# A change to a kernel

A Trainium2 kernel in Tile. Each change is traced through the code before it is run; then its result is given, and at the end why.

## The inputs

From the reference program:

~~~python
D_MODEL = 1024
BATCH = 1
SEQ = 256
DEPTH = 2
HEAD_DIM = 64
ATTN_SCALE = HEAD_DIM ** -0.5
ROPE_THETA = 10000.0
Q_BLOCK = 128
NEG_INF = -1e30
NORM_EPS = 1e-6
A_HEADS = D_MODEL // (4 * HEAD_DIM)
A_KV_HEADS = max(1, A_HEADS // 2)
A_WINDOW = 128
B_HEADS = D_MODEL // (4 * HEAD_DIM)
B_KV_HEADS = 1
CMP_STRIDE = 16
CMP_LEN = 2 * CMP_STRIDE
CMP_HIDDEN = 4 * HEAD_DIM
SLC_LEN = 64
SLC_TOPK = 16
NSA_WINDOW = 512
SLC_FORCED_SCORE = 1e9
C_HEAD_DIM = 128
C_HEADS = D_MODEL // (2 * C_HEAD_DIM)
CONV_WIDTH = 4
GDN_CHUNK = 64
D_FF_RAW = -(-8 * D_MODEL // 3)
D_FF = -(-D_FF_RAW // 256) * 256
A_Q = A_HEADS * HEAD_DIM
A_KV = A_KV_HEADS * HEAD_DIM
B_Q = B_HEADS * HEAD_DIM
B_KV = B_KV_HEADS * HEAD_DIM
B_GATES = 3 * B_HEADS
C_QK = C_HEADS * C_HEAD_DIM
MIX_WIDTH = A_Q + B_Q + C_QK
IN_SPLITS = (A_Q, A_KV, A_KV, B_Q, B_KV, B_KV, B_KV, B_KV, B_KV, B_KV, B_GATES, 3 * C_QK, C_QK, C_HEADS, C_HEADS)
IN_WIDTH = sum(IN_SPLITS)
DEPTH_2 = 1
N_MEM = 256
CHUNK = 128
def setup_inputs(seed=0):
    out = dict(first_inputs(seed))
    for name, value in second_inputs(seed + 1).items():
        if name != "x":
            out[name + "_2"] = value
    return out
def setup_inputs(seed=0):
    import zlib
    import numpy as np
    out = dict(_drawn_inputs(seed))
    spreads = {}
    factors = {'ada_b': 2.738,
     'attn_sinks': 8.0,
     'cmp_k_w1': 3.826,
     'cmp_k_w2': 3.483,
     'cmp_pe_k': 8.0,
     'cmp_pe_v': 4.766,
     'gdn_A_log': 3.168,
     'ffn1_norm_2': 5.863,
     'mix_norm_2': 2.848,
     'sgu_ln_g_2': 8.0,
     'sgu_ln_b_2': 8.0,
     'out_norm_a_2': 5.605,
     'out_norm_b_2': 5.472,
     'cross_norm_2': 8.0,
     'mem_norm_2': 8.0,
     'ffn2_norm_2': 8.0,
     'final_norm_2': 2.754}
    for name, (base, spread) in spreads.items():
        noise = np.random.default_rng([zlib.crc32(name.encode()), seed]).standard_normal(out[name].shape)
        drawn = base * np.exp(spread * noise) if base else spread * noise
        out[name] = jnp.asarray(drawn.astype(out[name].dtype))
    for name, factor in factors.items():
        out[name] = (out[name] * factor).astype(out[name].dtype)
    return out
~~~

## The kernel

This version passes the check below. Parts that the changes do not touch are left out, as marked.

~~~python
import math
from collections import OrderedDict
import numpy as np
import concourse.bass as bass
import concourse.tile as tile
from concourse import mybir
F32 = mybir.dt.float32
F32R = mybir.dt.float32r
I32 = mybir.dt.int32
AF = mybir.ActivationFunctionType
OP = mybir.AluOpType
AX = mybir.AxisListType
PSUM = bass.MemoryType.PSUM
D = 1024
S = 256
L = 2
FF = 2816
NF = FF // 128
EPS = 1e-6
LN_EPS = 1e-5
NEG = -1e30
CHUNK_COLS = 1104
A_HEAD_ORDER = (0, 2, 1, 3)
# ... lines 24 to 42 left out
WIN = _win_groups()
# ... lines 44 to 80 left out
    off = 0
# ... lines 82 to 86 left out
PLAN, WBIG = _plan()
def _pack_weights(inputs):
    big = np.empty(WBIG, np.float32)
    for k, (off, n, spec) in PLAN.items():
# ... lines 91 to 110 left out
    def __init__(self):
        self.at, self.n = {}, 0
    def add(self, name, n):
        self.at[name] = (self.n, n)
        self.n += n
COLS = _Cols()
# ... lines 117 to 122 left out
ROWS = _Cols()
# ... lines 124 to 126 left out
ROWS_N = ROWS.n
CONST = _Cols()
# ... lines 129 to 134 left out
    def put(name, a):
        o, n = CONST.at[name]
        out[:, o:o + n] = np.asarray(a, np.float32).reshape(128, n)
# ... lines 138 to 144 left out
    cc, ss = np.zeros((128, 2, 64)), np.zeros((128, 2, 64))
# ... lines 146 to 167 left out
        off = (r // (2 * b) == c // (2 * b)) & (r // b % 2 == 0) & (c // b % 2 == 1)
# ... lines 169 to 172 left out
    def dil(dist):
        n = ((dist >= 0) & (dist <= 128)).astype(int)
        n = n + ((dist >= 0) & (dist % 4 == 0)) + ((dist >= 0) & (dist % 16 == 0))
        return np.where(n > 0, np.log(np.maximum(n, 1)), NEG)
# ... lines 177 to 183 left out
    def put(name, a):
        o, n = COLS.at[name]
        cols[:, o:o + n] = a.reshape(128, n)
# ... lines 187 to 222 left out
MARKS = None
def drain(a):
    for _ in a:
        pass
def merge(a, b):
    live = [a, b]
    while live:
        for g in list(live):
            if next(g, live) is live:
                live.remove(g)
class Net:
    def __init__(self, tc, ins, out):
        self.tc, self.nc, self.ins, self.out = tc, tc.nc, ins, out
        self.uid = 0
        self.pre = {}
    def xk(self, m):
        return self.x[:, m]
    def x2(self, b):
        return self.x[:, 2 * b:2 * b + 2].rearrange("p a t -> p (a t)")
    def name(self, n):
        self.uid += 1
        return f"{n}_{self.uid}"
    def halt(self, stop):
        self.n_done = getattr(self, "n_done", 0) + 1
        return self.n_done >= stop
    def mark(self, l):
        if MARKS is not None:
            MARKS.append((self.nc.next_id(), l))
    def bank(self, tag, bufs):
        return self.psum.tile([128, 512], F32, tag=self.name("pst"), name=self.name("ps" + tag))
    def ps(self):
        return self.bank("b", 4)
    def pi(self):
        return self.bank("i", 2)
    def pw(self):
        return self.bank("w", 2)
    def slot(self, n, width, dt, tag, bufs):
        nm = self.name(n)
        return self.work.tile([128, width], dt, tag=nm, name=nm)
    def g4(self, n="g4"):
        return self.slot(n, 1024, F32, "s4", self.n4)
    def g2(self, n="g2", dt=F32):
        return self.slot(n, 512, dt, "s2", self.n2)
    def c2(self, n="c2"):
        return self.slot(n, 512, F32, "c2", self.nc2)
    def g1(self, n="g1", dt=F32):
        nm = self.name(n)
        return self.common.tile([128, 256], dt, tag=nm, name=nm)
    def col(self, w, n="col", bufs=2):
        nm = self.name(n)
        return self.common.tile([128, w], F32, name=nm, tag=nm)
    def cc(self, name):
        o, n = CONST.at[name]
        return self.consts[:, o:o + n]
    def pc(self, name):
        o, n = COLS.at[name]
        return self.colt[:, o:o + n]
    def pr(self, name):
        o, n = ROWS.at[name]
        return self.rowt[:, o:o + n]
    def fetch(self, key, tag="raw", bufs=5):
        off, n, _ = PLAN[key]
        cols = CHUNK_COLS if tag == "raw" else 1024
        raw = self.raw.tile([128, cols], F32, tag=tag, name=self.name("raw"), bufs=bufs)
        w = self.ins["wbig"]
        self.nc.sync.dma_start(raw[:, :n], bass.AP(tensor=w.tensor, offset=w.offset + off, ap=[[n, 128], [1, n]]))
        return raw[:, :n]
    def ahead(self, keys):
        for k in keys:
            self.pre[k] = self.weight(k)
    def weight(self, key):
        if key in self.pre:
            return self.pre.pop(key)
        r = self.fetch(key)
        n = PLAN[key][1]
        hi = self.hl.tile([128, CHUNK_COLS], F32R, tag="hi", name=self.name("hi"))
        lo = self.hl.tile([128, CHUNK_COLS], F32R, tag="lo", name=self.name("lo"))
        self.nc.scalar.activation(hi[:, :n], r, AF.Copy)
        self.nc.vector.tensor_tensor(lo[:, :n], r, hi[:, :n].bitcast(F32), op=OP.subtract)
        return hi[:, :n], lo[:, :n]
    def mm(self, out, lhsT, rhs, start=True, stop=True):
        self.nc.tensor.matmul(out, lhsT, rhs, start=start, stop=stop)
    def mm3(self, out, l, r, start, stop):
        self.mm(out, l[0], r[0], start, False)
        self.mm(out, l[0], r[1], False, False)
        self.mm(out, l[1], r[0], False, stop)
    def tr(self, out, in_):
        self.nc.tensor.transpose(out, in_, self.cc("ident"))
    def b3(self, a, n):
        return a[:, None, :].to_broadcast([128, n, a.shape[1]])
    def bc(self, a, n):
        return a[:, :, None].to_broadcast([128, a.shape[1], n])
    def rstd(self, dst, src, n, scale, eps):
        self.nc.vector.tensor_scalar(dst, src, scale, eps, op0=OP.mult, op1=OP.add)
        self.nc.gpsimd.tensor_tensor(dst, dst, self.mhalf[:, :n], op=OP.pow)
    def row_rstd(self, halves, outs):
        n = len(halves)
        ss, r = self.col(2, "ss"), self.col(1, "rs")
        for i, (a, o) in enumerate(zip(halves, outs)):
            self.nc.scalar.activation(o, a, AF.Square, accum_out=ss[:, i:i + 1])
        if n == 2:
            self.nc.vector.tensor_tensor(ss[:, 0:1], ss[:, 0:1], ss[:, 1:2], op=OP.add)
        self.rstd(r, ss[:, 0:1], 1, 1.0 / (512 * n), EPS)
        return r
    def normed(self, halves, outs):
        r = self.row_rstd(halves, outs)
        for a, o in zip(halves, outs):
            self.nc.vector.tensor_scalar(o, a, r, None, op0=OP.mult)
    def split(self, src, hi, lo):
        self.nc.scalar.activation(hi, src, AF.Copy)
        self.nc.vector.tensor_tensor(lo, src, hi.bitcast(F32), op=OP.subtract)
    def to_hT(self, xn, scale, hi, lo, kcs):
        nc = self.nc
        banks = [self.ps() for _ in range(len(kcs) // 2)]
        for t in range(2):
            for i, kc in enumerate(kcs):
                o = (i % 2) * 256 + t * 128
                c = kc % 4 * 128
                self.tr(banks[i // 2][:, o:o + 128], xn[t][kc // 4][:, c:c + 128])
        for i, kc in enumerate(kcs):
            p, s = banks[i // 2][:, (i % 2) * 256:(i % 2) * 256 + 256], scale[:, kc:kc + 1]
            nc.scalar.activation(hi(kc), p, AF.Copy, scale=s)
            nc.vector.scalar_tensor_tensor(lo(kc), p, s, hi(kc).bitcast(F32), op0=OP.mult, op1=OP.subtract)
    def square(self, b, gain=None, x=None):
        sq = self.c2("sq2")
        if gain is None:
            self.nc.scalar.activation(sq, self.x2(b) if x is None else x, AF.Square)
        else:
            for j in range(2):
                m = 2 * b + j
                self.nc.scalar.activation(sq[:, j * 256:j * 256 + 256], self.xk(m), AF.Square, scale=gain[:, m:m + 1])
        if b == 3:
            return [sq[:, :256], sq[:, 256:]]
        s = self.g1("sqs")
        self.nc.vector.tensor_tensor(s, sq[:, :256], sq[:, 256:], op=OP.add)
        return [s]
    def sums(self, sq):
        p = self.pi()
        for i, s in enumerate(sq):
            for t in range(2):
                self.mm(p[:, t:t + 1], s[:, t * 128:t * 128 + 128], self.cc("one")[:, 0:1], i == 0 and t == 0,
                        i == len(sq) - 1 and t == 1)
        return p[:, :2]
    def spread(self, r):
        p = self.pi()
        for t in range(2):
            self.mm(p[:, t * 128:t * 128 + 128], r[:, t:t + 1].to_broadcast([128, 128]), self.cc("ident"))
        return p[:, :256]
    def token_rstd(self, sq):
        r = self.col(2, "trs")
        self.rstd(r, self.sums(sq), 2, 1.0 / D, EPS)
        return r
    def norm_block(self, m, R, scale, shift, hi, lo):
        v, act = self.nc.vector, self.nc.scalar
        t = self.g1("hv")
        v.scalar_tensor_tensor(t, self.xk(m), scale[:, m:m + 1], R, op0=OP.mult, op1=OP.mult)
        if shift is None:
            self.split(t, hi(m), lo(m))
        else:
            b = shift[:, m:m + 1]
            act.activation(hi(m), t, AF.Identity, bias=b)
            v.scalar_tensor_tensor(lo(m), t, b, hi(m).bitcast(F32), op0=OP.add, op1=OP.subtract)
    def scaled(self, m, scale, hi, lo, x=None):
        s = scale[:, m:m + 1]
        x = self.xk(m) if x is None else x
        self.nc.scalar.activation(hi(m), x, AF.Copy, scale=s)
        self.nc.vector.scalar_tensor_tensor(lo(m), x, s, hi(m).bitcast(F32), op0=OP.mult, op1=OP.subtract)
    def new_hT(self):
        t = [self.hpool.tile([128, 8, 256], F32R, tag=n, name=self.name(n)) for n in ("hhi", "hlo")]
        return [lambda kc, a=a: a[:, kc] for a in t]
    def pairs(self, n=4):
        t = [[self.common.tile([128, 512], F32R, tag="oT", name=self.name("oT"), bufs=8) for _ in range(2)] for _ in range(n)]
        return [lambda kc, w=w: t[kc // 2][w][:, (kc % 2) * 256:(kc % 2) * 256 + 256] for w in range(2)], t
    def norm_hT(self, sq, scale, shift=None, dst=None):
        self.mark("norm")
        hi, lo = dst or self.new_hT()
        R = self.spread(self.token_rstd(sq))
        for m in range(8):
            self.norm_block(m, R, scale, shift, hi, lo)
        return hi, lo
    def ws(self, keys, hT, turns=False):
        p = self.pw()
        n = len(keys)
        w = [[a.rearrange("p (k c) -> p k c", k=8) for a in self.weight(key)] for key in keys] if turns else None
        order = [(j, kc) for kc in range(8) for j in range(n)] if turns else [(j, kc) for j in range(n) for kc in range(8)]
        for j, kc in order:
            if not turns and kc == 0:
                w = {j: [a.rearrange("p (k c) -> p k c", k=8) for a in self.weight(keys[j])]}
            o = p[:, j * 256:j * 256 + 256]
            if turns:
                first, last = (j, kc) == order[0], (j, kc) == order[-1]
            else:
                first, last = kc == 0, kc == 7
            self.mm3(o, (w[j][0][:, kc], w[j][1][:, kc]), (hT[0](kc), hT[1](kc)), first, last)
        return p
    def tok(self, keys, hT, outs):
        n = 8 // len(keys)
        for i, key in enumerate(keys):
            wh, wl = (a.rearrange("p (k c) -> p k c", k=n) for a in self.weight(key))
            for t in range(2):
                ts = slice(t * 128, t * 128 + 128)
                for k in range(n):
                    kc = n * i + k
                    self.mm3(outs[t], (hT[0](kc)[:, ts], hT[1](kc)[:, ts]), (wh[:, k], wl[:, k]), kc == 0, kc == 7)
    def accs(self):
        return [self.ps() for _ in range(4)]
    def into(self, accs, m, l, w, first, last):
        o = accs[m // 2][:, (m % 2) * 256:(m % 2) * 256 + 256]
        ms = slice(m * 128, m * 128 + 128)
        self.mm3(o, (w[0][:, ms], w[1][:, ms]), l, first and m % 2 == 0, last and m % 2 == 1)
    def rows(self, accs, t, l, w, first, last):
        ts = slice(t * 128, t * 128 + 128)
        for h in range(2):
            hs = slice(h * 512, h * 512 + 512)
            self.mm3(accs[t][h], (l[0][:, ts], l[1][:, ts]), (w[0][:, hs], w[1][:, hs]), first, last)
    def project(self, name, l, oT, accs, after=(), late=2):
        key = lambda j: (name, l, j) if l is not None else (name, j)
        self.mark("proj")
        for j in range(8 - late):
            w = self.weight(key(j))
            for m in range(8):
                self.into(accs, m, (oT[0](j), oT[1](j)), w, j == 0, False)
        ws = [self.weight(key(j)) for j in range(8 - late, 8)]
        self.ahead(after)
        for b in range(4):
            for i, w in enumerate(ws):
                j = 8 - late + i
                for m in (2 * b, 2 * b + 1):
                    self.into(accs, m, (oT[0](j), oT[1](j)), w, False, j == 7)
    def setup(self):
        nc, ins = self.nc, self.ins
        self.mark("pre")
        self.consts = self.fix.tile([128, CONST.n], F32, name="constt")
        self.colt = self.fix.tile([128, COLS.n], F32, name="colt")
        self.rowt = self.fix.tile([128, ROWS_N], F32, name="rowt")
        self.x = self.fix.tile([128, 8, S], F32, name="xres")
        self.mhalf = self.fix.tile([128, 8], F32, name="mhalf")
        self.crow = self.fix.tile([128, D], F32, name="crow")
        nc.sync.dma_start(self.colt, ins["cols"])
        nc.sync.dma_start(self.consts[:, :256], ins["consts"][:, :256])
        nc.vector.memset(self.mhalf, -0.5)
        r = ins["c"]
        nc.sync.dma_start(self.crow, bass.AP(tensor=r.tensor, offset=r.offset, ap=[[0, 128], [1, D]]))
        nc.scalar.activation(self.crow, self.crow, AF.Silu)
        self.mod = {}
    def setup2(self):
        nc, ins = self.nc, self.ins
        nc.sync.dma_start(self.consts[:, 256:], ins["consts"][:, 256:])
        r = ins["rows"]
        nc.sync.dma_start(self.rowt, bass.AP(tensor=r.tensor, offset=r.offset, ap=[[0, 128], [1, ROWS_N]]))
    def ada(self, l, js):
        nc = self.nc
        self.mark("ada")
        if l not in self.mod:
            self.mod[l] = self.fix.tile([128, 48], F32, name=f"mod{l}")
        m = self.mod[l]
        for j in js:
            w = self.fetch(("ada", l, j), "side", 2)
            self.nc.vector.tensor_tensor_reduce(w, w, self.crow, 1.0, 0.0, OP.mult, OP.add, m[:, j:j + 1])
    def ada_bias(self, l, j0, j1):
        m = self.mod[l][:, j0:j1]
        self.nc.vector.tensor_tensor(m, m, self.pc(("ada_b", l))[:, j0:j1], op=OP.add)
    def mod_scale(self, l, norm, which):
        s = self.col(8, "msc")
        self.nc.vector.scalar_tensor_tensor(s, self.mod[l][:, 8 * which:8 * which + 8], 1.0, self.pc((norm, l)),
                                            op0=OP.add, op1=OP.mult)
        return s
    def residual(self, accs, gate=None, factor=None, scale=None, gain=None):
        v = self.nc.vector
        self.mark("resid")
        hT = self.new_hT() if scale is not None else None
        out, out2 = [], []
        for b in range(4):
            if gate is not None:
                for m in (2 * b, 2 * b + 1):
                    a = accs[b][:, (m % 2) * 256:(m % 2) * 256 + 256]
                    v.scalar_tensor_tensor(self.xk(m), a, gate[:, m:m + 1], self.xk(m), op0=OP.mult, op1=OP.add)
            elif factor is not None:
                v.scalar_tensor_tensor(self.x2(b), accs[b], factor, self.x2(b), op0=OP.mult, op1=OP.add)
            else:
                v.tensor_tensor(self.x2(b), accs[b], self.x2(b), op=OP.add)
            if scale is not None:
                for m in (2 * b, 2 * b + 1):
                    self.scaled(m, scale, *hT)
            else:
                out += self.square(b)
        if scale is not None:
            for b in range(4):
                out += self.square(b)
                if gain is not None:
                    out2 += self.square(b, gain)
        res = [out] + ([out2] if gain is not None else [])
        return (res, hT) if scale is not None else out
    def spread_sb(self, r):
        R = self.common.tile([128, 256], F32, tag="R", name=self.name("R"), bufs=1)
        self.nc.scalar.activation(R, self.spread(r), AF.Copy)
        return R
    def ffn(self, b, hT, side=None, R=None, after=()):
        nc = self.nc
        self.mark("ffn")
        accs = self.accs()
        p = self.ws([("gate", b, 0), ("up", b, 0)], hT, True)
        late = []
        for f in range(NF):
            a, hi, lo = self.g1("fa"), self.g1("fhi", F32R), self.g1("flo", F32R)
            if R is not None:
                s = self.c2("gu")
                nc.vector.tensor_tensor(s.rearrange("p (a t) -> p a t", a=2), p.rearrange("p (a t) -> p a t", a=2),
                                        self.b3(R, 2), op=OP.mult)
                p = s
            nc.scalar.activation(a, p[:, :256], AF.Silu)
            nc.vector.tensor_tensor(a, p[:, 256:], a, op=OP.mult)
            self.split(a, hi, lo)
            if f + 1 < NF:
                p = self.ws([("gate", b, f + 1), ("up", b, f + 1)], hT)
            w = self.weight(("dn", b, f))
            if f < NF - 2:
                for m in range(8):
                    self.into(accs, m, (hi, lo), w, f == 0, False)
            else:
                late.append(((hi, lo), w))
            if side is not None:
                side(f)
                self.mark("ffn")
        self.ahead(after)
        for k in range(4):
            for i, (l, w) in enumerate(late):
                for m in (2 * k, 2 * k + 1):
                    self.into(accs, m, l, w, False, i == 1)
        return accs
    def sigmoid_cols(self, dst, src):
        nc = self.nc
        nc.scalar.activation(dst, src, AF.Exp, scale=-1.0)
        nc.vector.tensor_scalar(dst, dst, 1.0, None, op0=OP.add)
        nc.vector.reciprocal(dst, dst)
# ... lines 558 to 573 left out
    def mixer(self, l, hT, after=()):
        nc, cc = self.nc, self.cc
        v, act = nc.vector, nc.scalar
        self.mark("m.tok")
        vt = self.work.tile([128, 2, 276], F32, tag="vt", name=self.name("vt"))
# ... lines 579 to 610 left out
        G = []
# ... lines 612 to 619 left out
        cmp = {}
# ... lines 621 to 623 left out
        hi, oT = self.pairs()
        self.attention(l, hT, vt, gates, kcf, vcmp, oT)
        accs = self.accs()
        self.mark("m.z")
        for g, w in enumerate(G):
            z = self.c2("z")
            p = self.ws([("win", l, ("z", 2 * g + j), 0) for j in range(2)], hT)
            act.activation(z, p, AF.Silu)
            p = self.pi()
            for i in range(2):
                for c in range(2):
                    o = (2 * c + i) * 128
                    self.tr(p[:, i * 256 + c * 128:i * 256 + c * 128 + 128], w["oc"][:, o:o + 128])
            o = self.c2("of")
            v.scalar_tensor_tensor(o, p, self.pc(("gdn_norm", l)), z, op0=OP.mult, op1=OP.mult)
            self.split(o, *oT[2 + g])
        if l == 0:
            self.ada(0, range(16, 40))
            self.ada_bias(0, 16, 40)
        self.project("wout", l, hi, accs, after)
        return accs
    def head(self, l, hT, g, i, w, dT, eg, egr, beta):
        nc, cc = self.nc, self.cc
        v, act = nc.vector, nc.scalar
        h = 2 * g + i
        self.mark("m.qkv")
        cw = self.pc(("conv", l))
        qkv = self.work.tile([128, 3, 256], F32, tag="qkv", name=self.name("qkv"))
        for j in range(3):
            f = 3 * h + j
            p = self.ws([("win", l, ("qkv", f), 0)], hT)[:, :256]
            y = self.g1("conv")
            act.activation(y, p, AF.Copy, scale=cw[:, 4 * f + 3:4 * f + 4])
            for tap in (2, 1, 0):
                d = 3 - tap
                v.scalar_tensor_tensor(y[:, d:], p[:, :256 - d], cw[:, 4 * f + tap:4 * f + tap + 1], y[:, d:],
                                       op0=OP.mult, op1=OP.add)
            act.activation(qkv[:, j], y, AF.Silu)
            yield
            self.mark("m.qkv")
        self.mark("m.ss")
        sq = self.c2("sq")
        act.activation(sq, qkv[:, 0:2].rearrange("p a b -> p (a b)"), AF.Square)
        p = self.ps()
        for c in range(2):
            for j in range(2):
                o = j * 256 + c * 128
                self.mm(p[:, 2 * c + j:2 * c + j + 1], sq[:, o:o + 128], cc("one")[:, 0:1])
        ssx = self.col(4, "ssx")
        rr = w["rr"].rearrange("p (c j i) -> p c j i", c=2, j=2)[:, :, :, i]
        cj = lambda a: a.rearrange("p (c j) -> p c j", c=2)
        v.tensor_scalar(ssx, p[:, :4], EPS, None, op0=OP.add)
        nc.gpsimd.tensor_tensor(rr, cj(ssx), cj(self.mhalf[:, :4]), op=OP.pow)
        rinv = self.col(2, "rinv")
        nb = w["nb"].rearrange("p (c i) -> p c i", c=2)[:, :, i]
        v.tensor_tensor(rinv, cj(ssx)[:, :, 1], rr[:, :, 1], op=OP.mult)
        v.tensor_tensor(nb, rr[:, :, 1], rr[:, :, 1], op=OP.mult)
        v.tensor_tensor(nb, nb, beta.rearrange("p (c h) -> p c h", c=2)[:, :, h], op=OP.mult)
        yield
        self.mark("m.trans")
        blk = lambda a: a.rearrange("p (c i t) -> p c i t", c=2, i=2)[:, :, i]
        p = self.ps()
        for part in range(2):
            for c in range(2):
                o = (2 * part + c) * 128
                self.tr(p[:, o:o + 128], qkv[:, 2 - part, c * 128:c * 128 + 128])
        p4 = p.rearrange("p (a c t) -> p a c t", a=2, c=2)
        v.tensor_tensor(blk(w["vr"]), p4[:, 0], self.bc(rinv, 128), op=OP.mult)
        v.tensor_tensor(blk(w["kd"]), p4[:, 1],
                        eg.rearrange("p (c h) -> p c h", c=2)[:, :, h][:, :, None].to_broadcast([128, 2, 128]), op=OP.mult)
        v.tensor_tensor(w["qd"][:, i * 128:i * 128 + 128], qkv[:, 0, 128:256], egr[:, h * 128:h * 128 + 128], op=OP.mult)
        self.mark("m.KK")
        p = self.ps()
        for c in range(2):
            cs = slice(c * 128, c * 128 + 128)
            self.mm(p[:, c * 256:c * 256 + 256].rearrange("p (j t) -> p j t", j=2), qkv[:, 1, cs], qkv[:, 0:2, cs])
        pv = p.rearrange("p (c j t) -> p c j t", c=2, j=2)
        v.tensor_tensor(blk(w["qk"]), pv[:, :, 0], blk(dT), op=OP.mult)
        for c in range(2):
            v.scalar_tensor_tensor(blk(w["N"])[:, c], pv[:, c, 1], nb[:, c:c + 1], blk(dT)[:, c], op0=OP.mult, op1=OP.mult)
        yield
    def inverse(self, w):
# ... lines 706 to 710 left out
        N, X, E = w["N"], self.c2("X"), self.c2("E")
        v.tensor_tensor(u4(X), u4(N), self.b3(self.cc("lev"), 4), op=OP.mult)
        v.tensor_tensor(u4(X), u4(X), self.b3(self.cc("ident"), 4), op=OP.add)
# ... lines 714 to 783 left out
    def compress(self, l, hT, out):
        nc, cc = self.nc, self.cc
# ... lines 786 to 789 left out
        for b in range(2):
            xpe = self.g2("xpe")
            xv.append(xpe.rearrange("p (l i) -> p l i", l=16))
            nc.gpsimd.memset(xpe, 0.0)
            src = bass.AP(tensor=p.tensor, offset=p.offset + 16 * b, ap=[p.ap[0], [1, 16], [16, 15]])
            v.tensor_tensor(xv[b][:, :, 0:15], src, self.bc(self.pc(("pe", l))[:, 16 * b:16 * b + 16], 15), op=OP.add)
        yield
        self.mark("m.cmp")
        ph = [self.ps() for _ in range(2)]
        for j in range(8):
            w = self.fetch(("cmp1", l, j), "side", 2).rearrange("p (l c) -> p l c", l=4)
            for i in range(4):
                ll = 4 * j + i
                g = ll % 4
                for kv in range(2):
                    ks = slice(64 * kv, 64 * kv + 64)
                    nc.tensor.matmul(ph[kv][32 * g:32 * g + 32, :256], xv[ll // 16][ks, ll % 16, :], w[ks, i, :], start=ll < 4,
                                     stop=ll >= 28, tile_position=(64 * kv, 32 * g))
            if j % 2:
                yield
                self.mark("m.cmp")
        hs = self.g2("hs")
        for kv in range(2):
# ... lines 813 to 816 left out
        hT1, hv, kcf, vcmp = (self.work.tile([128] + s, F32, tag=n, name=self.name(n)) for n, s in
# ... lines 818 to 834 left out
    def masked(self, out, src, mask, mx):
        self.nc.vector.tensor_tensor_reduce(out, src, mask, 1.0, -3.0e38, OP.add, OP.max, mx)
    def attention(self, l, hT, vt, gates, kcf, vcmp, oT):
        nc, cc = self.nc, self.cc
        v, act = nc.vector, nc.scalar
        self.mark("m.rope")
        C = cc("ropec").rearrange("p (t d) -> p t d", t=2)
        Sn = cc("ropes").rearrange("p (t a d) -> p t a d", t=2, a=2)
        rot, raw = [], None
# ... lines 844 to 863 left out
        def fm(srcs, scale, n):
            p = self.ps()
            for j, s in enumerate(srcs):
                for t in range(2):
                    self.tr(p[:, j * 256 + t * 128:j * 256 + t * 128 + 128], s(t))
            o = self.g2(n)
            act.activation(o, p, AF.Copy, scale=scale)
            return o.rearrange("p (j t) -> p j t", j=2)
# ... lines 872 to 892 left out
        sc = self.work.tile([128, 2, 4, 16], F32, tag="sc", name=self.name("sc"))
        pc = self.work.tile([128, 2, 4, 32], F32, tag="pcm", name=self.name("pcm"))
# ... lines 895 to 917 left out
        PA = []
# ... lines 919 to 967 left out
        PB = {}
# ... lines 969 to 1016 left out
                o = (2 * (h % 2) + br) * 128
                self.mm(po[rows, oc + 128:oc + 256], vt[:, 1, vs], k1[:, o:o + 128], False, br == 1)
        self.split(po, *oT[1])
    def row_bcast(self, name, n, off=0):
        r = self.ins[name]
        t = self.g2("row")
        self.nc.sync.dma_start(t[:, :n], bass.AP(tensor=r.tensor, offset=r.offset + off, ap=[[0, 128], [1, n]]))
        return t
    def mem_load(self):
        self.mem = [self.c2("mem") for _ in range(4)]
        for b in range(4):
            self.nc.sync.dma_start(self.mem[b].rearrange("p (a t) -> p a t", a=2), self.ins["mem"][:, 2 * b:2 * b + 2])
    def mem_kv(self):
        nc = self.nc
        self.memk = self.dram.tile([128, 2048], F32, name="memk")
        self.memv = self.dram.tile([128, 2048], F32, name="memv")
        mT, _ = self.pairs()
        for m in range(8):
            self.scaled(m, self.pc("mem_norm_2"), *mT, x=self.mem[m // 2][:, (m % 2) * 256:(m % 2) * 256 + 256])
        r = self.token_rstd([s for b in range(4) for s in self.square(b, x=self.mem[b])])
        R = self.spread_sb(r)
        for b in range(4):
            nc.sync.dma_start(self.x[:, 2 * b:2 * b + 2], self.ins["x"][:, 2 * b:2 * b + 2])
        self.mark("mem")
        for j in range(4):
            p = self.ws([("wk", 2 * j), ("wk", 2 * j + 1)], mT, j == 0)
            k = self.g2("memk")
            nc.vector.tensor_tensor(k.rearrange("p (a t) -> p a t", a=2), p.rearrange("p (a t) -> p a t", a=2),
                                    self.b3(R, 2), op=OP.mult)
            nc.sync.dma_start(self.memk[:, 512 * j:512 * j + 512], k)
        accs = [[self.ps() for _ in range(2)] for _ in range(2)]
        for j in range(8):
            w = self.weight(("wv", j))
            for t in range(2):
                self.rows(accs, t, (mT[0](j), mT[1](j)), w, j == 0, j == 7)
        for t in range(2):
            for h in range(2):
                k = self.g2("memv")
                nc.scalar.activation(k, accs[t][h], AF.Copy, scale=r[:, t:t + 1])
                o = t * 1024 + h * 512
                nc.sync.dma_start(self.memv[:, o:o + 512], k)
    def angles(self):
        nc = self.nc
        v = nc.vector
        self.mark("angles")
        pi = self.work.tile([128, 2], I32, tag="posi", name="posi")
        nc.sync.dma_start(pi, self.ins["pos"])
        pf, ang = self.col(2, "pf"), self.col(16, "ang")
        v.tensor_copy(pf, pi)
        v.tensor_tensor(ang.rearrange("p (t f) -> p t f", t=2), self.b3(self.cc("freq"), 2), self.bc(pf, 8), op=OP.mult)
        c1 = 6.28125
        c2 = float((np.array([2 * math.pi - c1], np.float32).view(np.uint32) & np.uint32(0xFFFFF000)).view(np.float32)[0])
        c3 = 2 * math.pi - c1 - c2
        out = []
        for shift in (0.25, 0.0):
            n, r = self.col(16, "rn"), self.col(16, "rr2")
            magic = 12582912.0
            v.tensor_scalar(n, ang, 1.0 / (2 * math.pi), shift, op0=OP.mult, op1=OP.add)
            v.tensor_scalar(n, n, magic, None, op0=OP.add)
            v.tensor_scalar(n, n, magic, None, op0=OP.subtract)
            for c in (c1, c2, c3):
                v.scalar_tensor_tensor(r, n, -c, ang if c == c1 else r, op0=OP.mult, op1=OP.add)
            if shift:
                v.tensor_scalar(r, r, math.pi / 2, None, op0=OP.add)
            v.tensor_scalar(r, r, 3.1415925, -3.1415925, op0=OP.min, op1=OP.max)
            nc.scalar.activation(r, r, AF.Sin)
            out.append(r.rearrange("p (t f) -> p t f", t=2))
        return out
    def mixer2(self, hT, r, cs, sn, after=()):
        nc, cc = self.nc, self.cc
        v, act = nc.vector, nc.scalar
        self.mark("2.gelu")
        lng, lnb = self.row_bcast("lng", 512), self.row_bcast("lnb", 512)
        wsg = self.g4("wsg")
        nc.sync.dma_start(wsg.rearrange("p (g i) -> p g i", g=8), self.ins["sguw"])
        w8 = wsg.rearrange("p (g i) -> p g i", g=8)
        v.tensor_tensor(w8, w8, self.b3(cc("upper"), 8), op=OP.mult)
        def proj(n):
            ps = [self.pw() for _ in range(2)]
            self.tok([("win2", n, h) for h in range(4)], hT, ps)
            return ps
        vg, u = self.g4("vg"), self.g4("u")
# ... lines 1099 to 1136 left out
        for which in range(2):
# ... lines 1138 to 1141 left out
            for t in range(2):
                h8 = x[:, t * 512:t * 512 + 512].rearrange("p (h d) -> p h d", h=8)
                x1, x2 = h8[:, :, 0:8], h8[:, :, 8:16]
                tm = [self.work.tile([128, 8, 8], F32, tag="rot2", name=self.name("rot2")) for _ in range(4)]
# ... lines 1146 to 1167 left out
        P = {}
# ... lines 1169 to 1206 left out
        self.to_hT(y, self.pc("out_norm"), yT[0], yT[1], range(0, 4))
        self.to_hT(y, self.pc("out_norm"), yT[0], yT[1], range(4, 8))
        accs = self.accs()
        self.project("wout2", None, yT, accs, after)
        return accs
    def cross(self, hT, r, after=()):
        nc = self.nc
        v, act = nc.vector, nc.scalar
        self.mark("cross")
        memk, memv = [self.g2("mk") for _ in range(4)], [self.g4("mv") for _ in range(2)]
        for h in range(4):
            nc.sync.dma_start(memk[h], self.memk[:, 512 * h:512 * h + 512])
        for t in range(2):
            nc.sync.dma_start(memv[t], self.memv[:, 1024 * t:1024 * t + 1024])
        oh, oT = self.pairs()
        for h in range(4):
            p = self.ws([("wq", 2 * h), ("wq", 2 * h + 1)], hT, h == 0)
            q = self.g2("xq")
            act.activation(q, p, AF.Copy, scale=1.0 / 16)
            p = self.ps()
            for t in range(2):
                for c in range(2):
                    self.mm(p[:, t * 256:t * 256 + 256], q[:, c * 256 + t * 128:c * 256 + t * 128 + 128],
                            memk[h][:, c * 256:c * 256 + 256], c == 0, c == 1)
            s = self.g2("xs")
            mx, sm = self.col(2, "xm"), self.col(2, "xsm")
# ... lines 1233 to 1254 left out
        accs = self.accs()
        self.project("wo", None, oh, accs, after)
        return accs
    def run(self, ctx, stop=99):
        from contextlib import ExitStack
        tc, nc = self.tc, self.nc
        pool = lambda n, b, c=ctx, **k: c.enter_context(tc.tile_pool(name=n, bufs=b, **k))
        self.fix = pool("fix", 1)
        self.common = pool("common", None)
        self.raw = pool("raw", 5)
# ... lines 1265 to 1271 left out
        def finish(unused=None):
            for t in range(2):
                for k in range(2):
                    p = self.ps()
                    for j in range(4):
                        self.tr(p[:, j * 128:j * 128 + 128], self.xk(4 * k + j)[:, t * 128:t * 128 + 128])
                    o = self.c2("out")
                    nc.scalar.activation(o, p, AF.Copy)
                    nc.sync.dma_start(self.out[t * 128:t * 128 + 128, k * 512:k * 512 + 512], o)
        with ExitStack() as c1:
            self.work = pool("work1", None, c1)
            self.pools.append(self.work)
            self.nc2, self.n2 = 17, 13
            self.mem_load()
            self.mem_kv()
            self.setup2()
            self.ada(0, range(0, 16))
            self.ada_bias(0, 0, 16)
            sq = [s for b in range(4) for s in self.square(b)]
            first = lambda b: [("gate", b, 0), ("up", b, 0)]
            for l in range(L):
                hT = self.norm_hT(sq, self.mod_scale(l, "norm_mix", 1), self.mod[l][:, 0:8])
                sq = self.residual(self.mixer(l, hT, first(l)), gate=self.mod[l][:, 16:24])
                if self.halt(stop): return finish()
                hT = self.norm_hT(sq, self.mod_scale(l, "norm_ffn", 4), self.mod[l][:, 24:32])
                def side(f):
                    if l == 0:
                        js = [(0, 40 + f)] if f < 8 else [(1, j) for j in range(48) if j * 14 // 48 == f - 8]
                        for q, j in js:
                            self.ada(q, [j])
                accs = self.ffn(l, hT, side, after=[("win", 1, "tok", i) for i in range(2)] if l == 0 else first(2))
                if l == 0:
                    self.ada_bias(0, 40, 48)
                    self.ada_bias(1, 0, 48)
                    sq = self.residual(accs, gate=self.mod[l][:, 40:48])
                if self.halt(stop): return finish(self.residual(accs, gate=self.mod[l][:, 40:48]) if l else None)
            g12 = self.col(8, "g12", 1)
            nc.vector.tensor_tensor(g12, self.pc("fin1"), self.pc("ffn1_norm_2"), op=OP.mult)
            sq, hT = self.residual(accs, gate=self.mod[1][:, 40:48], scale=g12, gain=self.pc("fin1"))
        with ExitStack() as c2:
            self.work = pool("work2", None, c2)
# ... lines 1313 to 1323 left out
            R = self.spread(r)
            for m in range(8):
                v.scalar_tensor_tensor(self.xk(m), self.xk(m), self.pc("fin1")[:, m:m + 1], R, op0=OP.mult, op1=OP.mult)
            cs, sn = self.angles()
            accs = self.ffn(2, hT, R=R2, after=[("win2", 1, h) for h in range(2)])
            (sq,), hT = self.residual(accs, factor=0.5, scale=self.pc("mix_norm_2"))
            if self.halt(stop): return finish()
            accs = self.mixer2(hT, self.token_rstd(sq), cs, sn, [("wq", 0), ("wq", 1)])
            (sq,), hT = self.residual(accs, scale=self.pc("cross_norm_2"))
            if self.halt(stop): return finish()
            accs = self.cross(hT, self.token_rstd(sq), first(3))
            (sq,), hT = self.residual(accs, scale=self.pc("ffn2_norm_2"))
            if self.halt(stop): return finish()
            R = self.spread_sb(self.token_rstd(sq))
            diag = self.g4("diag").rearrange("p (m c) -> p m c", m=8)
            for m in range(8):
                v.tensor_scalar(diag[:, m], self.cc("ident"), self.pc("fin2")[:, m:m + 1], None, op0=OP.mult)
            sq = self.residual(self.ffn(3, hT, R=R), factor=0.5)
            if self.halt(stop): return finish()
            self.mark("fin")
            banks = {(t, k): (self.pw() if k else self.ps()) for t in range(2) for k in range(2)}
            for k in range(2):
                for j in range(4):
                    for t in range(2):
                        self.mm(banks[t, k][:, j * 128:j * 128 + 128], self.xk(4 * k + j)[:, t * 128:t * 128 + 128], diag[:, 4 * k + j])
            r = self.token_rstd(sq)
            for t in range(2):
                for k in range(2):
# ... lines 1352 to 1356 left out
                    nc.sync.dma_start(self.out[t * 128:t * 128 + 128, k * 512:k * 512 + 512], o)
def build(tc, ins, out, stop=99):
    from contextlib import ExitStack
    with ExitStack() as ctx:
        net = Net(tc, ins, out)
        net.run(ctx, stop)
_OUT = (1, S, D)
def kernel(**inputs):
# ... lines 1365 to 1368 left out
    arrays, ins = {}, {}
    for name, a in packed.items():
        arrays[f"in_{name}_dram"] = a
        ins[name] = nc.dram_tensor(f"in_{name}_dram", a.shape, mybir.dt.from_np(a.dtype), kind="ExternalInput").ap()
    out = nc.dram_tensor("out_0_dram", (S, D), F32, kind="ExternalOutput").ap()
# ... lines 1374 to 1378 left out
~~~

## The check

Each version is built for the chip and then run in the instruction-level simulator with its race detector on. The run must end, and the outputs must be finite and agree with the reference within bounds. A version can fail by a data race, a semaphore race, a deadlock, NaN or inf, wrong values, a read of memory that it has not written, or a refusal by the build. The simulator fills memory that was never written with NaN and refuses most reads of bytes that still belong to an earlier tile. Tile gives a tile its slot at its first write; tiles of one tag take their slots in the order in which the code first writes them, while other ready work may be reordered; a deadlock over slots is found when the kernel is built. The race detector takes semaphore waits and drains, with what follows from them, as order. Queue order serves between TensorE's matmuls and transposes, except in the row-tile case below; on another engine it does not order a compute instruction's write after an earlier compute instruction's read, whatever the distance. It also counts as data races, when nothing orders them, two engines on one PSUM bank and 32-partition quadrant, reads included; two matmuls from different row tiles of one tiling mode into one bank and quadrant; and two Pool instructions in which different Q7 cores both read or both write the same 16 partitions, the cores being counted from each operand's start partition. A wait on an engine's compute instruction covers its earlier compute instructions. Most reads of SBUF or PSUM bytes last written under another tensor's name are refused, padding included.

## Change 1, to the kernel above

~~~diff
--- before.py
+++ after.py
@@ -235,6 +235,8 @@
         self.tc, self.nc, self.ins, self.out = tc, tc.nc, ins, out
         self.uid = 0
         self.pre = {}
+        self.ada_jobs, self.ada_rate, self.ada_due, self.ada_last = [], 0.0, 0.0, None
+        self.load_last = None
     def xk(self, m):
         return self.x[:, m]
     def x2(self, b):
@@ -285,8 +287,15 @@
         cols = CHUNK_COLS if tag == "raw" else 1024
         raw = self.raw.tile([128, cols], F32, tag=tag, name=self.name("raw"), bufs=bufs)
         w = self.ins["wbig"]
-        self.nc.sync.dma_start(raw[:, :n], bass.AP(tensor=w.tensor, offset=w.offset + off, ap=[[n, 128], [1, n]]))
+        d = self.nc.sync.dma_start(raw[:, :n], bass.AP(tensor=w.tensor, offset=w.offset + off, ap=[[n, 128], [1, n]]))
+        if key[0] != "cmp1":
+            if self.load_last is not None:
+                self.order(d, self.load_last)
+            self.load_last = d
         return raw[:, :n]
+    def order(self, later, earlier):
+        self.tc.add_manual_dep(later.ins, earlier.ins.name,
+                               mybir.DependencyInfo(mybir.DependencyClass.NoSync, mybir.DependencyReason.DATA), reason="order")
     def ahead(self, keys):
         for k in keys:
             self.pre[k] = self.weight(k)
@@ -298,8 +307,19 @@
         hi = self.hl.tile([128, CHUNK_COLS], F32R, tag="hi", name=self.name("hi"))
         lo = self.hl.tile([128, CHUNK_COLS], F32R, tag="lo", name=self.name("lo"))
         self.nc.scalar.activation(hi[:, :n], r, AF.Copy)
-        self.nc.vector.tensor_tensor(lo[:, :n], r, hi[:, :n].bitcast(F32), op=OP.subtract)
+        d = self.nc.vector.tensor_tensor(lo[:, :n], r, hi[:, :n].bitcast(F32), op=OP.subtract)
+        self.split_last = d
+        if self.ada_last is not None:
+            self.order(d, self.ada_last)
+            self.ada_last = None
+        self.ada_due += self.ada_rate
+        while self.ada_due >= 1 and self.ada_jobs:
+            self.ada(*self.ada_jobs.pop(0))
+            self.ada_due -= 1
         return hi[:, :n], lo[:, :n]
+    def ada_spread(self, jobs, weights):
+        assert not self.ada_jobs
+        self.ada_jobs, self.ada_rate, self.ada_due = list(jobs), len(jobs) / weights, 0.999
     def mm(self, out, lhsT, rhs, start=True, stop=True):
         self.nc.tensor.matmul(out, lhsT, rhs, start=start, stop=stop)
     def mm3(self, out, l, r, start, stop):
@@ -452,33 +472,29 @@
     def setup(self):
         nc, ins = self.nc, self.ins
         self.mark("pre")
-        self.consts = self.fix.tile([128, CONST.n], F32, name="constt")
+        self.consts = self.fix.tile([128, CONST.n + D], F32, name="constt")
         self.colt = self.fix.tile([128, COLS.n], F32, name="colt")
         self.rowt = self.fix.tile([128, ROWS_N], F32, name="rowt")
         self.x = self.fix.tile([128, 8, S], F32, name="xres")
         self.mhalf = self.fix.tile([128, 8], F32, name="mhalf")
-        self.crow = self.fix.tile([128, D], F32, name="crow")
+        self.crow = self.consts[:, CONST.n:]
         nc.sync.dma_start(self.colt, ins["cols"])
         nc.sync.dma_start(self.consts[:, :256], ins["consts"][:, :256])
         nc.vector.memset(self.mhalf, -0.5)
         r = ins["c"]
         nc.sync.dma_start(self.crow, bass.AP(tensor=r.tensor, offset=r.offset, ap=[[0, 128], [1, D]]))
         nc.scalar.activation(self.crow, self.crow, AF.Silu)
-        self.mod = {}
+        self.mod = [self.fix.tile([128, 48], F32, name=f"mod{l}") for l in range(L)]
     def setup2(self):
         nc, ins = self.nc, self.ins
-        nc.sync.dma_start(self.consts[:, 256:], ins["consts"][:, 256:])
+        nc.sync.dma_start(self.consts[:, 256:CONST.n], ins["consts"][:, 256:])
         r = ins["rows"]
         nc.sync.dma_start(self.rowt, bass.AP(tensor=r.tensor, offset=r.offset, ap=[[0, 128], [1, ROWS_N]]))
-    def ada(self, l, js):
-        nc = self.nc
+    def ada(self, l, j):
         self.mark("ada")
-        if l not in self.mod:
-            self.mod[l] = self.fix.tile([128, 48], F32, name=f"mod{l}")
         m = self.mod[l]
-        for j in js:
-            w = self.fetch(("ada", l, j), "side", 2)
-            self.nc.vector.tensor_tensor_reduce(w, w, self.crow, 1.0, 0.0, OP.mult, OP.add, m[:, j:j + 1])
+        w = self.fetch(("ada", l, j), "side", 2)
+        self.ada_last = self.nc.vector.tensor_tensor_reduce(w, w, self.crow, 1.0, 0.0, OP.mult, OP.add, m[:, j:j + 1])
     def ada_bias(self, l, j0, j1):
         m = self.mod[l][:, j0:j1]
         self.nc.vector.tensor_tensor(m, m, self.pc(("ada_b", l))[:, j0:j1], op=OP.add)
@@ -517,7 +533,7 @@
         R = self.common.tile([128, 256], F32, tag="R", name=self.name("R"), bufs=1)
         self.nc.scalar.activation(R, self.spread(r), AF.Copy)
         return R
-    def ffn(self, b, hT, side=None, R=None, after=()):
+    def ffn(self, b, hT, R=None, after=()):
         nc = self.nc
         self.mark("ffn")
         accs = self.accs()
@@ -541,9 +557,6 @@
                     self.into(accs, m, (hi, lo), w, f == 0, False)
             else:
                 late.append(((hi, lo), w))
-            if side is not None:
-                side(f)
-                self.mark("ffn")
         self.ahead(after)
         for k in range(4):
             for i, (l, w) in enumerate(late):
@@ -637,9 +650,7 @@
             o = self.c2("of")
             v.scalar_tensor_tensor(o, p, self.pc(("gdn_norm", l)), z, op0=OP.mult, op1=OP.mult)
             self.split(o, *oT[2 + g])
-        if l == 0:
-            self.ada(0, range(16, 40))
-            self.ada_bias(0, 16, 40)
+        self.ada_bias(l, 16 if l == 0 else 24, 40 if l == 0 else 48)
         self.project("wout", l, hi, accs, after)
         return accs
     def head(self, l, hT, g, i, w, dT, eg, egr, beta):
@@ -797,7 +808,7 @@
         self.mark("m.cmp")
         ph = [self.ps() for _ in range(2)]
         for j in range(8):
-            w = self.fetch(("cmp1", l, j), "side", 2).rearrange("p (l c) -> p l c", l=4)
+            w = self.fetch(("cmp1", l, j), "cmp", 2).rearrange("p (l c) -> p l c", l=4)
             for i in range(4):
                 ll = 4 * j + i
                 g = ll % 4
@@ -1020,7 +1031,8 @@
     def row_bcast(self, name, n, off=0):
         r = self.ins[name]
         t = self.g2("row")
-        self.nc.sync.dma_start(t[:, :n], bass.AP(tensor=r.tensor, offset=r.offset + off, ap=[[0, 128], [1, n]]))
+        self.order(self.nc.sync.dma_start(t[:, :n], bass.AP(tensor=r.tensor, offset=r.offset + off, ap=[[0, 128], [1, n]])),
+                   self.load_last)
         return t
     def mem_load(self):
         self.mem = [self.c2("mem") for _ in range(4)]
@@ -1060,7 +1072,7 @@
         v = nc.vector
         self.mark("angles")
         pi = self.work.tile([128, 2], I32, tag="posi", name="posi")
-        nc.sync.dma_start(pi, self.ins["pos"])
+        self.order(nc.sync.dma_start(pi, self.ins["pos"]), self.load_last)
         pf, ang = self.col(2, "pf"), self.col(16, "ang")
         v.tensor_copy(pf, pi)
         v.tensor_tensor(ang.rearrange("p (t f) -> p t f", t=2), self.b3(self.cc("freq"), 2), self.bc(pf, 8), op=OP.mult)
@@ -1088,7 +1100,7 @@
         self.mark("2.gelu")
         lng, lnb = self.row_bcast("lng", 512), self.row_bcast("lnb", 512)
         wsg = self.g4("wsg")
-        nc.sync.dma_start(wsg.rearrange("p (g i) -> p g i", g=8), self.ins["sguw"])
+        self.order(nc.sync.dma_start(wsg.rearrange("p (g i) -> p g i", g=8), self.ins["sguw"]), self.load_last)
         w8 = wsg.rearrange("p (g i) -> p g i", g=8)
         v.tensor_tensor(w8, w8, self.b3(cc("upper"), 8), op=OP.mult)
         def proj(n):
@@ -1215,9 +1227,11 @@
         self.mark("cross")
         memk, memv = [self.g2("mk") for _ in range(4)], [self.g4("mv") for _ in range(2)]
         for h in range(4):
-            nc.sync.dma_start(memk[h], self.memk[:, 512 * h:512 * h + 512])
-        for t in range(2):
-            nc.sync.dma_start(memv[t], self.memv[:, 1024 * t:1024 * t + 1024])
+            d = nc.sync.dma_start(memk[h], self.memk[:, 512 * h:512 * h + 512])
+            self.order(d, self.load_last)
+        for t in range(2):
+            d = nc.sync.dma_start(memv[t], self.memv[:, 1024 * t:1024 * t + 1024])
+            self.order(d, self.load_last)
         oh, oT = self.pairs()
         for h in range(4):
             p = self.ws([("wq", 2 * h), ("wq", 2 * h + 1)], hT, h == 0)
@@ -1283,26 +1297,24 @@
             self.pools.append(self.work)
             self.nc2, self.n2 = 17, 13
             self.mem_load()
+            self.ada_spread([(0, j) for j in range(16)], 16)
             self.mem_kv()
             self.setup2()
-            self.ada(0, range(0, 16))
             self.ada_bias(0, 0, 16)
             sq = [s for b in range(4) for s in self.square(b)]
             first = lambda b: [("gate", b, 0), ("up", b, 0)]
             for l in range(L):
                 hT = self.norm_hT(sq, self.mod_scale(l, "norm_mix", 1), self.mod[l][:, 0:8])
+                self.ada_spread([(0, j) for j in range(16, 40)] if l == 0 else [(1, j) for j in range(24, 48)], 22)
                 sq = self.residual(self.mixer(l, hT, first(l)), gate=self.mod[l][:, 16:24])
                 if self.halt(stop): return finish()
                 hT = self.norm_hT(sq, self.mod_scale(l, "norm_ffn", 4), self.mod[l][:, 24:32])
-                def side(f):
-                    if l == 0:
-                        js = [(0, 40 + f)] if f < 8 else [(1, j) for j in range(48) if j * 14 // 48 == f - 8]
-                        for q, j in js:
-                            self.ada(q, [j])
-                accs = self.ffn(l, hT, side, after=[("win", 1, "tok", i) for i in range(2)] if l == 0 else first(2))
+                if l == 0:
+                    self.ada_spread([(0, j) for j in range(40, 48)] + [(1, j) for j in range(24)], 60)
+                accs = self.ffn(l, hT, after=[("win", 1, "tok", i) for i in range(2)] if l == 0 else first(2))
                 if l == 0:
                     self.ada_bias(0, 40, 48)
-                    self.ada_bias(1, 0, 48)
+                    self.ada_bias(1, 0, 24)
                     sq = self.residual(accs, gate=self.mod[l][:, 40:48])
                 if self.halt(stop): return finish(self.residual(accs, gate=self.mod[l][:, 40:48]) if l else None)
             g12 = self.col(8, "g12", 1)
@@ -1335,10 +1347,12 @@
             (sq,), hT = self.residual(accs, scale=self.pc("ffn2_norm_2"))
             if self.halt(stop): return finish()
             R = self.spread_sb(self.token_rstd(sq))
+            accs = self.ffn(3, hT, R=R)
             diag = self.g4("diag").rearrange("p (m c) -> p m c", m=8)
             for m in range(8):
-                v.tensor_scalar(diag[:, m], self.cc("ident"), self.pc("fin2")[:, m:m + 1], None, op0=OP.mult)
-            sq = self.residual(self.ffn(3, hT, R=R), factor=0.5)
+                self.order(v.tensor_scalar(diag[:, m], self.cc("ident"), self.pc("fin2")[:, m:m + 1], None, op0=OP.mult),
+                           self.split_last)
+            sq = self.residual(accs, factor=0.5)
             if self.halt(stop): return finish()
             self.mark("fin")
             banks = {(t, k): (self.pw() if k else self.ps()) for t in range(2) for k in range(2)}
~~~

### Trace

**1. The diff, hunk by hunk.**
- `__init__`: adds the job list, rate, due counter, `ada_last` and `load_last`.
- `fetch`: keeps the DMA handle and chains every load except `cmp1` with a NoSync edge; adds `order`.
- `weight`: chains the `lo` subtraction behind the last ada reduce, then issues due ada jobs; adds `ada_spread`.
- `setup`: `constt` grows by D columns, `crow` becomes its tail, and both `mod` tiles are created there.
- `setup2`: the destination becomes `256:CONST.n`.
- `ada`: one column per call.
- `ffn`: `side` is removed.
- `mixer`: only `ada_bias` remains, 16:40 for layer 0 and 24:48 for layer 1.
- `compress`: tag `cmp` replaces `side`, two buffers of 1024 fp32.
- `row_bcast`, `angles`, `mixer2`, `cross`: DMAs are chained behind `load_last`.
- `run`: three kinds of `ada_spread` call; `diag` moves behind `ffn(3)`.

**2. First spread: is every column written before `ada_bias(0, 0, 16)`?** There are 16 jobs over 16 weights, so the rate is 1.0 and the counter starts at 0.999. In `mem_kv`, `ws` runs four times with two keys, and `("wv", j)` runs eight times: 16 calls, none in `pre`. Call 1 makes 1.999, issues column 0 and leaves 0.999. Call 8 issues column 7; call 16 issues column 15. Rounding is far below the 0.999 margin. The columns are complete before the bias line in `run`.

**3. Layer 0 mixer: 24 jobs over 22 weights.** Rate 1.0909. Call 1 makes 2.0899 and issues two jobs, leaving 0.0899. Call 2 makes 1.1808 and issues one. After 22 calls the total is 24.999, so all 24 are out.

Do 22 calls precede `ada_bias`? `head` makes three qkv calls for each of four heads, 12. The z loop makes two per group; heads are indexed `2 * g + i` with four heads, so two groups give 4. The rest lies in lines left out, but the widths bound it. `IN_WIDTH` is 3220. The token part is 276 columns (`vt`), and 8·276 = 2208 = 2·1104, matching two chunks of `CHUNK_COLS` and the key `("win", 1, "tok", i)` with `range(2)`. The remaining 2944 columns are 23 times 128; 12 of these 23 are qkv and 4 are z, leaving 7. The total is 2 + 23 = 25, provided the unseen lines make one call for each 128 columns. 25 covers 22. The z loop stands before `ada_bias`, so those calls count.

**4. Layer 1 mixer, where `pre` hits shorten the count.** `weight` returns at `self.pre.pop(key)` before the counter moves. `ffn` of layer 0 preloads the two token chunks, so 23 of 25 calls count, still above 22. The jobs are `(1, 24..47)` and the bias is 24:48. Columns 0:24 are biased after the layer 0 ffn, and gate 16:24 is read after the layer 1 mixer. Each column is biased once.

**5. Layer 0 ffn: 32 jobs over 60.** `NF` is 22: 44 gate/up calls and 22 down calls, 66. `first(0)` was preloaded by `project`, so 64 count inside the loop. At rate 0.5333, call 1 makes 1.5323 and issues one job; call 30 brings the total to 16.999, 16 jobs; call 60 to 32.999, all 32. Rounding cannot consume the margin. `ada_bias(0, 40, 48)` and `ada_bias(1, 0, 24)` follow. Jobs are empty at every later `ada_spread`, so its assert holds.

**6. Does the shared `constt` tile leave `crow` unwritten or overwritten?** `crow` is `consts[:, CONST.n:]`, 1024 columns, loaded and passed through Silu in `setup`. The constants cover `:256` and `256:CONST.n`; source and destination of the latter both have `CONST.n - 256` columns. `setup2` is issued after the first ada reads but touches other bytes. Name, owner and dtype are the same throughout, and Tile orders overlapping accesses. The vector operands all start at partition 0, so the quadrants agree.

**7. Can the load chain deadlock?** Each edge goes from a later-written instruction to an earlier one: `load_last` is replaced only after `order`, and `ada_last` is an already traced reduce. A side load needs the reduce of two side tiles earlier, which needs its own load and `crow`, all earlier in the code. A raw load needs a split five tiles back, which needs an `hl` slot.

Could an `hl` slot wait on a matmul written later? In `ffn`, the two late down weights and the two `after` weights are all live before the late matmuls, four pairs. That was so before the change, and the change adds no `hl` tile; the buffer count is left out. The added ada work uses only `side`, and no ada reduce depends on a matmul written later. No cycle forms.

**8. Why `cmp1` stays unchained, and the tag split.** Sharing `side` with ada jobs would have tied compress matmuls to the ada sequence. The separate `cmp` tag holds two tiles consumed in order by `j`, and tile j+2 waits on matmuls of tile j. The view `p (l c)` with `l=4` fits 1024 columns.

**9. Are NoSync edges enough?** They add scheduling order only. Every pair shares an engine: DMA with DMA on sync, subtraction or `tensor_scalar` with vector instructions. No data correctness rests on them. Sync queue order does not make DMAs complete in order, as the Trainium skill's DMA page states; the reads of `memk` and `memv` still get their waits from Tile's own tracking of the DRAM tiles.

**10. Moved `diag`.** It is written after `ffn(3)` and before the final matmuls. `split_last` is set by the last `dn` weight. `ident` and `fin2` are long since loaded, and in-between code does not read `diag`. The later first write shortens its life in the pool.

**11. Null handles.** `row_bcast`, `angles`, `mixer2` and `cross` run after many fetches, so `load_last` is set. `split_last` likewise.

**12. Space.** The `cmp` tag adds 2·4096 = 8192 bytes per partition. `crow` moves without growth, and `mod` is created earlier at the same size. The pool lines are partly left out, so the total cannot be formed. This stays the open risk.

**13. Weighing.** No race, unwritten read or cycle was found. The riskiest new access is `ada_bias` reading `mod[1][:, 24:48]` inside the layer 1 mixer, closed by 23 counted weights against 22 in `ada_spread`. The remaining doubts are the added 8 KiB and the unseen mixer lines. The forecast is that the version passes.

Verdict before the run: it passes the check (chance of passing: 80 in 100).

### Result

The version passed the check.

## Why change 1 passed

A near version read memory that it had not written, or went out of bounds:

~~~text
RuntimeError: Attempt to read data for sbuf tensor mod1_87 (id: 13) accessed memory that's partially uninitialized
~~~

From that version to this one (the hunks that bear on the fault; 8 others are left out):

~~~diff
--- before.py
+++ after.py
@@ -1302,5 +1306,5 @@
             for l in range(L):
                 hT = self.norm_hT(sq, self.mod_scale(l, "norm_mix", 1), self.mod[l][:, 0:8])
-                self.ada_spread([(0, j) for j in range(16, 40)] if l == 0 else [(1, j) for j in range(24, 48)], 24)
+                self.ada_spread([(0, j) for j in range(16, 40)] if l == 0 else [(1, j) for j in range(24, 48)], 22)
                 sq = self.residual(self.mixer(l, hT, first(l)), gate=self.mod[l][:, 16:24])
                 if self.halt(stop): return finish()
~~~

The place that bears on the message is the layer 1 mixer: `self.ada_bias(l, 16 if l == 0 else 24, 40 if l == 0 else 48)` reads `mod[1][:, 24:48]`, and its 24 columns are written only as `weight` calls come round. A call served by `self.pre.pop(key)` returns before `self.ada_due += self.ada_rate`, and layer 0's ffn preloads two token chunks. If the mixer makes 25 calls before the bias, as the printed widths suggest, layer 1 counts 23.

The near version spread 24 jobs over 24 weights. The counter starts at 0.999 and the rate is 1.0, so 23 calls issue 23 jobs and column 47 stays unwritten when the bias reads it. That fits the message, which names `mod1_87` as "partially uninitialized". Layer 0 has no such preload and would count 25, enough for 24, which fits the absence of a complaint about `mod0`.

With 22 as divisor the rate is 24/22 and all 24 jobs are out by the 22nd call (24.999), with one call to spare if layer 1 counts 23. The rule is the message's: bytes must be written before they are read. That column 47 is the missing one is likely; the message does not name it.

On a chip. No chip run of this version is shown, and a pass in the simulator leaves that open.

The trace in hindsight. The forecast was right. Step 4 decided it: preloaded weights skip the counter, so 23 calls stand against 22. Recounted: 16 calls for 16 jobs; 2.0899 then 1.1808, and 24.999 after 22 calls; 66 ffn weights less 2 preloaded, 64, against 60; 8192 bytes for `cmp`. 

Steps 3 and 4 rested on left-out mixer lines for nine of the 25 calls, the two token chunks and seven further calls; step 7 on the unseen `hl` count, step 12 on unseen pools. The pass settles the space and build-time deadlock doubts. The two runs together confine the total to 24 or 25: layer 0 met 24, while layer 1, two fewer, fell short of 24 yet reached 22.

To carry over. When work is spread over calls to a helper, count the calls that reach the counter before the reader, leaving out those served from a prefetch cache, in each layer separately. Compare that count with the divisor.
